# A change to a kernel

A Trainium2 kernel in raw Bass. Each change is traced through the code before it is run; then its result is given, and at the end why.

## The inputs

From the reference program:

~~~python
D_MODEL = 1024
BATCH = 1
SEQ = 256
DEPTH = 1
DEC_BATCH = 1
DEC_SEQ = 64
PAST_LEN = 512
CHUNK = 64
EPS = 1e-6
D_S5 = 512
S5_GROUP = 16
S5_GROUPS = D_S5 // S5_GROUP
S5_STATE = 64
ML_HEADS = 4
ML_HEAD_DIM = 128
D_ML = ML_HEADS * ML_HEAD_DIM
N_EXPERTS = 32
TOP_K = 4
D_FF = 1024
SWIGLU_LIMIT = 7.0
SWIGLU_ALPHA = 1.702
MOE_BLOCK = 128
D_IN = D_S5 + 4 * D_ML + 2 * ML_HEADS + 2 * D_MODEL
kernel_name = 'hybrid_s5_mlstm_moe_stream_step'
~~~

The reference program's inputs, by name, type and shape:

~~~text
x_prompt: float32 [1, 256, 1024]
x_sample: float32 [1, 64, 1024]
state_s5_re: float32 [1, 1, 32, 64]
state_s5_im: float32 [1, 1, 32, 64]
state_ml_C: float32 [1, 1, 4, 128, 128]
state_ml_n: float32 [1, 1, 4, 128]
state_ml_m: float32 [1, 1, 4]
norm_mix: float32 [1, 1024]
w_in: float32 [1, 1024, 4616]
b_ig: float32 [1, 4]
b_fg: float32 [1, 4]
s5_a_re: float32 [1, 32, 64]
s5_a_im: float32 [1, 32, 64]
s5_log_dt: float32 [1, 32]
s5_b_re: float32 [1, 32, 64, 16]
s5_b_im: float32 [1, 32, 64, 16]
s5_c_re: float32 [1, 32, 16, 64]
s5_c_im: float32 [1, 32, 16, 64]
s5_d: float32 [1, 512]
w_s5_glu: float32 [1, 512, 2048]
ml_gn: float32 [1, 512]
w_ml_out: float32 [1, 512, 1024]
w_out: float32 [1, 1024, 1024]
norm_moe: float32 [1, 1024]
w_router: float32 [1, 1024, 32]
b_router: float32 [1, 32]
w_gate_up: float32 [1, 32, 1024, 2048]
b_gate_up: float32 [1, 32, 2048]
w_down: float32 [1, 32, 1024, 1024]
b_down: float32 [1, 32, 1024]
norm_final: float32 [1024]
~~~

## The kernel

This version passes the check below. Parts that the changes do not touch are left out, as marked.

~~~python
from contextlib import ExitStack
import numpy as np
import concourse.bass as bass
from concourse import mybir
P = 128
ALU = mybir.AluOpType
ACT = mybir.ActivationFunctionType
AX_X = mybir.AxisListType.X
F32 = mybir.dt.float32
BF16 = mybir.dt.bfloat16
I32 = mybir.dt.int32
U32 = mybir.dt.uint32
D = 1024
DK = D // P
TP, TS = 256, 64
T = TP + TS
TILES = [(0, 128), (128, 128), (256, 64)]
CH = 64
NC = T // CH
NCP = TP // CH
DS5, S5G, S5C, S5P = 512, 32, 16, 64
NJ = S5G * S5P // P
H, HD = 4, 128
NE, TOPK, FF = 32, 4, 1024
FK = FF // P
SLOT = 64
MAXB = -(-T // SLOT)
EPS = 1e-6
LIMIT, ALPHA = 7.0, 1.702
# ... lines 30 to 37 left out
C_ID, C_TRI, C_ONE, C_SLOT, C_EXP = 0, 128, 256, 384, 512
# ... lines 39 to 41 left out
CHUNK = 2048
GU_CHUNKS, DN_CHUNKS = DK, FK // 2
CHUNKS = GU_CHUNKS + DN_CHUNKS
def shape_constants():
    c = np.zeros((P, C_ALL), np.float32)
    r = np.arange(P)
# ... lines 48 to 54 stand in the diff
    for par in range(2):
# ... lines 56 to 60 left out
def hybrid_stream_step(nc, a, out):
    with ExitStack() as ctx:
        def sb(name, shape, dt=F32):
            return ctx.enter_context(nc.sbuf_tensor(name, shape, dt))
        sems = {}
        def S(name):
            if name not in sems:
                sems[name] = ctx.enter_context(nc.semaphore(name))
            return sems[name]
        class Order:
            def __init__(self, eng, name):
                self.eng, self.sem, self.count = eng, S(name), 0
            def start(self, ins):
                self.count += 1
                ins.then_inc(self.sem, 1)
            def wait(self):
                self.eng.wait_ge(self.sem, self.count)
# ... lines 78 to 81 left out
        m2 = sb("m2", [P, 12288])
        acc = sb("acc", [P, 3, D])
        xnT = sb("xnT", [P, DK, T])
        uT = sb("uT", [P, 4, T])
        oT = sb("oT", [P, 4, T])
# ... lines 87 to 90 left out
        st = sb("st", [P, 24])
        tab = sb("tab", [P, NE, 6])
        sm = sb("sm", [P, 640])
        rm = sb("rm", [H, T])
# ... lines 95 to 101 stand in the diff
        def flat(t):
            n = len(t.shape)
            if n == 2:
                return t[:, :]
            names = " ".join("abcde"[:n - 1])
            return t.rearrange(f"p {names} -> p ({names})")
        def cut(ap, *dims):
            names = "abcde"[:len(dims)]
            return ap.rearrange(f"p ({' '.join(names)}) -> p {' '.join(names)}", **dict(zip(names, dims)))
# ... lines 111 to 113 left out
            def take(self, *dims):
                n = int(np.prod(dims))
                self.at += n
                assert self.at <= self.end
                return cut(self.buf[:, self.at - n:self.at], *dims) if len(dims) > 1 else self.buf[:, self.at - n:self.at]
# ... lines 119 to 143 left out
        prm = w.take(20, P)[0:NJ]
        (A_RE, A_IM, H0R, H0I, DAI, RED, MAG, COS, SIN, FR, FI, X0, X1, X2, DEN, LDT) = range(16)
# ... lines 146 to 149 left out
        gS, gM = gates[:, 0], gates[:, 1]
        wr = cut(m2[:, 0:3 * CHUNK], 3, CHUNK)
        w = Space(m2, 3 * CHUNK)
        xn = w.take(3, D)
        w = Space(m2, 3 * CHUNK)
        ttmp = [w.take(NJ // 2, P), w.take(NJ // 2, P)]
# ... lines 156 to 165 stand in the diff
        hb = w.take(FK, 2, SLOT)
        osb = w.take(2 * 512)
        xeT, sg, hT = w.take(DK, SLOT), w.take(FK, SLOT), w.take(FK, SLOT)
# ... lines 169 to 171 left out
        cur = w.take(6)
# ... lines 173 to 184 stand in the diff
        pcol = w.take(7, NJ)
# ... lines 186 to 193 left out
        msk = w.take(3, NE)
        tk = w.take(NE)
# ... lines 196 to 219 left out
        for g, dmas in enumerate(groups):
            total[g % 3] += 16 * len(dmas)
# ... lines 222 to 230 stand in the diff
        for j in range(NJ + 2):
            if j < NJ:
                plan[S5_AT + j].append(("s5_in", j))
            if j >= 2:
                plan[S5_AT + j].append(("s5_out", j - 2))
        for c in range(NC):
# ... lines 237 to 248 stand in the diff
        block = ctx.enter_context(nc.Block())
        def expert_chunk(eng, c, e):
            dst = ring[:, c * CHUNK:(c + 1) * CHUNK]
            if c < GU_CHUNKS:
                src = a["w_gate_up"][0, bass.ds(e, 1), c * P:(c + 1) * P, :].rearrange("a p n -> p (a n)")
            else:
                k = 2 * (c - GU_CHUNKS)
                src = a["w_down"][0, bass.ds(e, 1), k * P:(k + 2) * P, :].rearrange("a (k p) n -> p (a k) n", p=P)
                dst = cut(dst, 2, D)
            eng.dma_start(dst, src).then_inc(S(f"w_landed{c}"), 16)
        @block.sync
        def _(sp):
            for i, (t0, n) in enumerate(TILES):
                sp.dma_start(acc[0:n, i, :], x_rows[i]).then_inc(S(f"x_landed{i}"), 16)
            sp.dma_start(cst[:, :], a["consts"][:, 0:C_KEEP]).then_inc(S("cst_landed"), 16)
            for g, dmas in enumerate(groups):
                if g >= 3:
                    sp.wait_ge(S("group_used"), g - 2)
                for kk, c0, src in dmas:
                    dst = cut(wr[:, g % 3], kk, CHUNK // kk)[:, :, c0:c0 + src.shape[2]]
                    sp.dma_start(dst, src).then_inc(S(f"slot_landed{g % 3}"), 16)
                if g == 23:
                    sp.wait_ge(S("hT_read"), NC)
                    sp.wait_ge(S("cn_ready"), NC)
# ... lines 273 to 279 stand in the diff
                        expert_chunk(sp, c, 0)
                if g == 26:
# ... lines 282 to 288 stand in the diff
            with sp.Fori(1, NE) as e:
                before = sp.value_load(cum[0:1, bass.ds(e, 1)], min_val=1, max_val=NE * MAXB)
                for c in range(CHUNKS):
                    sp.wait_ge(S("chunks_used"), before * CHUNKS + (c + 1))
                    expert_chunk(sp, c, e)
            for i, (t0, n) in enumerate(TILES):
                sp.wait_ge(S("y_ready"), i + 1)
                sp.dma_start(y_rows[i], acc[0:n, i, :]).then_inc(S("y_stored"), 16)
            sp.wait_ge(S("y_stored"), 48)
        @block.tensor
        def _(pe):
            def turn(dst, src, n):
                return pe.transpose(dst, src, ident[0:n, 0:n])
# ... lines 302 to 314 stand in the diff
                pe.sem_inc(S("group_used"), 1)
            def s5_columns(_):
# ... lines 317 to 320 left out
            def gate_rows(_):
# ... lines 322 to 325 left out
            def biases(_):
# ... lines 327 to 330 left out
            def state_in(_):
# ... lines 332 to 411 left out
            def chunk(c):
# ... lines 413 to 420 left out
                mm.then_inc(S("a_done"), 1)
                if c > 0:
                    if c < NCP:
                        pe.wait_ge(S("cn_ready"), c)
                    state = cn[:, c % 2] if c < NCP else cn0
                    for h in range(H):
                        mm = pe.matmul(two(4, h, CH), qT[:, h, c * CH:(c + 1) * CH], state[:, h, :], start=True, stop=True)
# ... lines 428 to 434 stand in the diff
            def turn_chunk(c):
                pe.wait_ge(S("hn_ready"), c + 1)
                for h in range(H):
# ... lines 438 to 444 stand in the diff
                    turn(psum[:, 6, h * P:(h + 1) * P], cn[:, s, h, 0:HD], P)
                turn(psum[0:H, 7, 0:P], cn[:, s, :, HD], P).then_inc(S("co_done"), 1)
            def s5_out_states(_):
                pe.wait_ge(S("fin_ready"), 2 * NJ)
                pe.wait_ge(S("hT_read"), NC)
# ... lines 450 to 452 left out
            steps = dict(s5_columns=s5_columns, gate_rows=gate_rows, biases=biases, state_in=state_in,
                         c_matrix=c_matrix, b_matrix=b_matrix, row_columns=row_columns, decay_matrix=decay_matrix,
                         s5_in=s5_in, s5_out=s5_out, natural=natural, scores=scores, chunk=chunk, turn=turn_chunk,
                         states_out=states_out, s5_out_states=s5_out_states)
# ... lines 457 to 466 left out
            for j in range(T_GLU):
                project(j, j // 2, DK, xnT, (j % 2) * P)
                if j % 2 == 1:
                    group_used(j)
# ... lines 471 to 485 stand in the diff
                project(j, G_ML + i // 4, 4, oT, (i % 4) * P)
                if i % 4 == 3:
                    group_used(j)
            pe.wait_ge(S("mix_ready"), 8)
            j = T_OUT
# ... lines 491 to 499 stand in the diff
                group_used(j - 1)
            for i, (t0, n) in enumerate(TILES):
                pe.wait_ge(S("xm_ready"), i + 1)
                for k in range(DK):
                    mm = turn(psum[:, 2 + 2 * i + k // 4, (k % 4) * P:(k % 4) * P + n], xm[0:n, i, k * P:(k + 1) * P], n)
                mm.then_inc(S("xmT"), 1)
            pe.wait_ge(S("wrt_landed"), 32)
            for i, (t0, n) in enumerate(TILES):
                pe.wait_ge(S("xmT_ready"), i + 1)
                for k in range(DK):
# ... lines 510 to 513 left out
            for i, (t0, n) in enumerate(TILES):
                for b in range(i + 1):
                    nb = TILES[b][1]
                    before = cst[0:nb, C_TRI:C_TRI + n] if b == i else ones[0:nb, 0:n]
                    pe.matmul(psum[0:n, 4, i * NE:(i + 1) * NE], before, msk[0:nb, b, :], start=(b == 0), stop=(b == i))
            for b in range(3):
# ... lines 520 to 537 stand in the diff
                    for i in range(3):
# ... lines 539 to 541 left out
                mm.then_inc(S("gathered"), 1)
            def combine(g):
                pe.wait_ge(S("osb_ready"), 2 * g + 2)
                pe.wait_ge(S("pt_ready"), g + 1)
                for i, (t0, n) in enumerate(TILES):
                    for hf in range(2):
# ... lines 548 to 554 stand in the diff
                first = pe.value_load(cum[0:1, bass.ds(e, 1)], min_val=0, max_val=NE * MAXB)
                end = pe.value_load(cum[0:1, bass.ds(e + 1, 1)], min_val=1, max_val=NE * MAXB)
                with pe.Fori(first, end) as g:
                    pe.wait_ge(S("xe_ready"), g + 1)
                    pe.wait_ge(S("gus_ready"), 2 * g + 2)
                    for c in range(GU_CHUNKS):
# ... lines 561 to 566 left out
                        mm.then_inc(S("chunks_used"), 1)
                    gather(g + 1)
                    pe.wait_ge(S("gus_ready"), 2 * g + 4)
                    pe.wait_ge(S("osb_ready"), 2 * g + 2)
                    for m in range(FK):
                        mm = turn(psum[:, DN + m // 4, (m % 4) * P:(m % 4 + 1) * P], gus[:, m * P:(m + 1) * P], P)
                        if m % 4 == 3:
                            mm.then_inc(S("turned"), 1)
                    combine(g)
                    pe.wait_ge(S("pw_ready"), g + 1)
# ... lines 577 to 582 stand in the diff
                        for hf in range(2):
# ... lines 584 to 590 stand in the diff
        @block.scalar
        def _(act):
# ... lines 593 to 598 left out
            for n, x in ((A_RE, a["s5_a_re"][0]), (A_IM, a["s5_a_im"][0]), (H0R, a["state_s5_re"][0, 0]), (H0I, a["state_s5_im"][0, 0])):
                act.dma_start(prm[:, n, :], by_tile(x)).then_inc(S("prm_landed"), 16)
# ... lines 601 to 620 left out
            act.dma_start(n0n, a["state_ml_n"][0, 0]).then_inc(S("c0_landed"), 16)
# ... lines 622 to 634 stand in the diff
                act.sem_inc(S(name), 1)
            def gate_rows(_):
# ... lines 637 to 640 left out
                act.sem_inc(S("gate_rows"), 1)
# ... lines 642 to 644 left out
            def biases(_):
                act.wait_ge(S("bgT"), 1)
                nc.scalar.copy(flat(bg[:, :, :, :]), psum[:, 3, :]).then_inc(S("bg_ready"), 1)
            def state_in(_):
# ... lines 649 to 651 left out
            def c_matrix(_):
# ... lines 653 to 702 left out
            for j in range(T_GLU):
# ... lines 704 to 729 left out
                for step, n in plan[j]:
                    if step in steps:
                        steps[step](n)
# ... lines 733 to 754 stand in the diff
                nc.scalar.activation(f8[:, 4:8], t8[:, 0:4], ACT.Exp, bias=f8[:, 8:9], accum_out=f8[:, 9:10]).then_inc(S("top_exp"), 1)
            act.wait_ge(S("cum_ready"), 1)
            with act.Fori(0, NE) as e:
                first = act.value_load(cum[0:1, bass.ds(e, 1)], min_val=0, max_val=NE * MAXB)
                end = act.value_load(cum[0:1, bass.ds(e + 1, 1)], min_val=1, max_val=NE * MAXB)
                with act.Fori(first, end) as g:
                    act.wait_ge(S("chunks_used"), CHUNKS * g + (CHUNKS + GU_CHUNKS))
                    act.wait_ge(S("turned"), 2 * g + 2)
                    for hf in range(2):
                        nc.scalar.copy(gus[:, hf * 512:(hf + 1) * 512], psum[:, GU + hf, :]).then_inc(S("gus_ready"), 1)
                    for hf in range(2):
                        act.wait_ge(S("clamped"), 2 * g + hf + 1)
                        nc.scalar.activation(sg[:, 4 * hf:4 * hf + 4, :], hb[:, 4 * hf:4 * hf + 4, 0, :], ACT.Sigmoid,
                                             scale=ALPHA).then_inc(S("sg_ready"), 1)
                    act.wait_ge(S("chunks_used"), CHUNKS * g + 2 * CHUNKS)
                    act.wait_ge(S("combined"), 6 * g + 6)
# ... lines 771 to 777 stand in the diff
            act.wait_ge(S("states_stored"), 160)
        def angles(eng, do, part):
# ... lines 780 to 798 left out
        def _(pool):
# ... lines 800 to 835 left out
            def chunk(c):
                if c == 0:
                    pool.wait_ge(S("nat_read"), 2 * NC)
# ... lines 839 to 845 left out
            steps = dict(s5_in=s5_in, natural=natural, chunk=chunk)
            for j in range(T_ML):
# ... lines 848 to 884 stand in the diff
                    pool.wait_ge(S("gathered"), g + 1)
                    pool.sem_inc(S("pool_go"), 1)
                    for i in range(3):
# ... lines 888 to 899 stand in the diff
        @block.vector
        def _(dve):
            v = nc.vector
            do = Order(dve, "dve_order")
            def inverse_rms(i, n, k):
                dve.wait_ge(S("ss"), 3 * k + i + 1)
                v.tensor_scalar(st[0:n, 3 + i:4 + i], st[0:n, i:i + 1], 1.0 / D, EPS, ALU.mult, ALU.add).then_inc(S("ms"), 1)
                dve.wait_ge(S("rms"), 3 * k + i + 1)
                do(v.reciprocal(st[0:n, 9 + i:10 + i], st[0:n, 6 + i:7 + i]))
                return st[0:n, 9 + i:10 + i]
            for i, (t0, n) in enumerate(TILES):
                inv = inverse_rms(i, n, 0)
# ... lines 912 to 915 left out
            for i, (t0, n) in enumerate(TILES):
                dve.wait_ge(S("xT"), i + 1)
                src = cut(flat(psum[:, 2 + 2 * i:4 + 2 * i, :]), DK, P)[:, :, 0:n]
# ... lines 919 to 924 left out
            v.tensor_tensor(cut(q(X0), 2, S5P), cut(q(A_RE), 2, S5P), dt, ALU.mult).then_inc(S("dar"), 1)
# ... lines 926 to 931 left out
            do(v.tensor_scalar(q(RED), q(RED), PI_IN, -PI_IN, ALU.min, ALU.max))
# ... lines 933 to 940 stand in the diff
            do(v.tensor_tensor(q(X2), q(A_IM), q(A_IM), ALU.mult))
# ... lines 942 to 953 left out
            def s5_columns(_):
                dve.wait_ge(S("prmT"), 1)
                v.tensor_copy(flat(pcol), psum[:, 2, 0:7 * NJ]).then_inc(S("pcol_ready"), 1)
# ... lines 957 to 963 left out
                for par in range(2):
                    s, c = slice(64 * par, 64 * par + 64), slice(S5C * par, S5C * par + S5C)
# ... lines 966 to 971 stand in the diff
                dve.wait_ge(S("gate_rows"), 1)
# ... lines 973 to 988 left out
            def state_in(_):
                pass
            def decay_matrix(h):
# ... lines 992 to 1032 left out
            def chunk(c):
# ... lines 1034 to 1054 left out
                dve.sem_inc(S("cn_ready"), 1)
# ... lines 1056 to 1074 left out
                do.wait()
                dve.sem_inc(S("hn_ready"), 1)
            def turn(c):
                dve.wait_ge(S("hT_done"), c + 1)
                for h in range(H):
                    o = oT[:, h, c * CH:(c + 1) * CH]
                    do.start(v.scalar_tensor_tensor(out=o, in0=psum[:, 2, h * CH:(h + 1) * CH], scalar=vc[:, 12 + h:13 + h],
# ... lines 1082 to 1088 stand in the diff
                if p == 0:
# ... lines 1090 to 1098 stand in the diff
                        steps[step](n)
                if j >= T_GLU and j % 2 == 1:
                    glu((j - T_GLU) // 2)
            dve.wait_ge(S("glu_done"), 8)
# ... lines 1103 to 1133 stand in the diff
                dve.wait_ge(S("logits"), i + 1)
                do(v.tensor_tensor(lg, psum[0:n, i, 0:NE], brt[0:n, :], ALU.add))
# ... lines 1136 to 1139 left out
                dve.sem_inc(S("top_ready"), 1)
                m = msk[0:n, i, :]
                do(v.tensor_scalar(m, exps[0:n, :], f8[:, 0:1], None, ALU.is_equal))
# ... lines 1143 to 1149 stand in the diff
                do(v.reciprocal(f8[:, 10:11], f8[:, 9:10]))
                do(v.tensor_scalar(f8[:, 11:15], f8[:, 4:8], f8[:, 10:11], None, ALU.mult))
                for k in range(TOPK):
                    dst = tk[0:n, :] if k else lg
# ... lines 1154 to 1182 stand in the diff
            def add(g, k):
                i, hf = k // 2, k % 2
                n = TILES[i][1]
                dve.wait_ge(S("combined"), 6 * g + (k + 1))
                x = acc[0:n, i, hf * 512:(hf + 1) * 512]
                v.tensor_tensor(x, x, psum[0:n, CB + hf, :], ALU.add).then_inc(S("added"), 1)
            x_columns(0)
            with dve.Fori(0, NE) as e:
                first = dve.value_load(cum[0:1, bass.ds(e, 1)], min_val=0, max_val=NE * MAXB)
                end = dve.value_load(cum[0:1, bass.ds(e + 1, 1)], min_val=1, max_val=NE * MAXB)
                with dve.Fori(first, end) as g:
# ... lines 1194 to 1203 left out
                    for hf in range(2):
                        m4 = slice(4 * hf, 4 * hf + 4)
                        add(g, hf)
                        dve.wait_ge(S("sg_ready"), 2 * g + (hf + 1))
                        v.tensor_tensor(sg[:, m4], hb[:, m4, 0, :], sg[:, m4], ALU.mult).then_inc(S("swished"), 1)
                        dve.wait_ge(S("swished"), 2 * g + (hf + 1))
                        dve.wait_ge(S("up_clamped"), 2 * g + (hf + 1))
# ... lines 1211 to 1213 left out
                        add(g, k)
# ... lines 1215 to 1226 stand in the diff
_INS = ["x_prompt", "x_sample", "state_s5_re", "state_s5_im", "state_ml_C", "state_ml_n", "state_ml_m",
# ... lines 1228 to 1247 left out
~~~

## The check

Each version is built for the chip and then run in the instruction-level simulator with its race detector on. The run must end, and the outputs must be finite and agree with the reference within bounds. A version can fail by a data race, a semaphore race, a deadlock, NaN or inf, wrong values, a read of memory that it has not written, or a refusal by the build. The simulator fills memory that was never written with NaN and refuses most reads of bytes that still belong to an earlier tile. The race detector takes semaphore waits and drains, with what follows from them, as order. Queue order serves between TensorE's matmuls and transposes, except in the row-tile case below; on another engine it does not order a compute instruction's write after an earlier compute instruction's read, whatever the distance. It also counts as data races, when nothing orders them, two engines on one PSUM bank and 32-partition quadrant, reads included; two matmuls from different row tiles of one tiling mode into one bank and quadrant; and two Pool instructions in which different Q7 cores both read or both write the same 16 partitions, the cores being counted from each operand's start partition. A wait on an engine's compute instruction covers its earlier compute instructions. Most reads of SBUF or PSUM bytes last written under another tensor's name are refused, padding included.

## Change 1, to the kernel above

~~~diff
--- before.py
+++ after.py
@@ -48,7 +48,7 @@
     c[:, C_ID:C_ID + P] = np.eye(P)
     c[:, C_TRI:C_TRI + P] = r[:, None] < r[None, :]
     c[:, C_ONE:C_ONE + P] = 1.0
-    c[:, C_SLOT:C_SLOT + P] = (r % SLOT)[None, :]
+    c[:, C_SLOT:C_SLOT + P] = (r % SLOT + 1)[None, :]
     c[:, C_EXP:C_EXP + NE] = np.arange(NE)[None, :]
     s = np.arange(CH)
     c[:CH, C_CAUSAL:C_CAUSAL + CH] = np.where(s[:, None] <= s[None, :], 0.0, -1e30)
@@ -95,7 +95,7 @@
         cum = sb("cum", [1, NE + 1], I32)
         cumf = sb("cumf", [1, 4, NE + 1])
         psum = ctx.enter_context(nc.psum_tensor("psum", [P, 8, 512], F32))
-        PJ = [psum[:, 0], psum[:, 1]]
+        PJ = [psum[:, 0], psum[:, 1], psum[:, 4], psum[:, 5]]
         GU, DN, XB, PTB, CB = 0, 2, 4, 5, 6
         ident = cst[:, C_ID:C_ID + P]
         ones = cst[:, C_ONE:C_ONE + P]
@@ -156,10 +156,11 @@
         btmp2 = w.take(4, NJ, S5C)
         w = Space(m2, 3 * CHUNK)
         kn = w.take(NC, H, HD)[0:CH]
+        WT_AT = w.at
         wt = w.take(H, NC, CH)[0:CH]
         cn = w.take(2, H, HD + 1)
         cn0 = w.take(H, HD + 1)
-        gtmp = m2[:, m2.shape[1] - T:]
+        gtmp = [m2[:, m2.shape[1] - T:], m2[:, WT_AT:WT_AT + T]]
         vn = cut(flat(acc[:, :, :])[0:CH, 0:NC * H * (HD + 1)], NC, H, HD + 1)
         w = Space(m2, 0, 3 * CHUNK)
         gus = w.take(2 * 512)
@@ -173,12 +174,14 @@
         w = Space(m2, 3 * CHUNK)
         parts = cut(w.take(3 * 3 * D // 2).bitcast(BF16), 3, 3, D)
         nmb = w.take(D)
-        square1 = cut(m2[:, CHUNK:CHUNK + 3 * D], 3, D)
+        rest = cut(m2[:, CHUNK:CHUNK + 3 * D], 3, D)
         square2 = cut(m2[:, 0:3 * D], 3, D)
         nfb = flat(uT[:, :, :])[:, 0:D]
+        bdn = flat(oT[:, :, :])[0:3 * NE, 0:D]
         w = Space(flat(gates[:, :, :, :]))
         xm = w.take(3, D)
-        bdn, gT = w.take(D)[0:NE], w.take(T)[0:NE]
+        bd3 = cut(w.take(D // 2).bitcast(BF16), 1, D)[0:3 * NE, 0]
+        sel = cut(w.take(NE * SLOT // 2).bitcast(BF16), NE, SLOT)[0:3 * NE]
         wrt = w.take(DK, NE)
         brt = w.take(NE)
         w = Space(sm)
@@ -222,9 +225,11 @@
             landed.append(total[g % 3])
         G_IN, G_GLU, G_ML, G_OUT = 0, 18, 22, 24
         T_GLU, T_ML, T_OUT = 36, 52, 60
-        S5_AT, ML_AT = 9, 28
+        def bank(j):
+            return PJ[j % 2] if j < T_GLU else PJ[j % 4]
+        S5_AT, ML_AT = 9, 27
         plan = {j: [] for j in range(T_ML)}
-        for j, step in ((2, "s5_columns"), (3, "gate_rows"), (4, "biases"), (4, "state_in"), (5, "c_matrix"),
+        for j, step in ((2, "s5_columns"), (3, "gate_rows"), (3, "tables"), (4, "biases"), (4, "state_in"), (5, "c_matrix"),
                         (6, "b_matrix"), (7, "row_columns")):
             plan[j].append((step, 0))
         plan[8] += [("decay_matrix", h) for h in range(H)]
@@ -237,12 +242,10 @@
             plan[17 + c].append(("natural", c))
         for h in range(H):
             plan[22 + h].append(("scores", h))
-        for c in range(NCP):
+        for c in range(NC):
             plan[ML_AT + 2 * c].append(("chunk", c))
             plan[ML_AT + 2 * c + 2].append(("turn", c))
-        plan[36] += [("states_out", 0)]
-        plan[37] += [("chunk", NCP)]
-        plan[39] += [("turn", NCP)]
+        plan[38] += [("states_out", 0)]
         plan[40] += [("states_out", 1), ("s5_out_states", 0)]
         for j in plan:
             plan[j].sort(key=lambda s: s[0] == "chunk")
@@ -273,7 +276,11 @@
                     sp.wait_ge(S("co_read"), 4)
                     for i, (t0, n) in enumerate(TILES):
                         sp.dma_start(acc[0:n, i, :], x_rows[i]).then_inc(S("res_landed"), 16)
-                    sp.dma_start(nmb, a["norm_moe"][0:1, :].to_broadcast([P, D])).then_inc(S("nmb_landed"), 16)
+                    sp.dma_start(nmb, a["norm_moe"][0:1, :].to_broadcast([P, D])).then_inc(S("res_landed"), 16)
+                if g == 25:
+                    sp.wait_ge(S("pj_done"), T_OUT)
+                    for q in range(3):
+                        sp.dma_start(bdn[q * NE:(q + 1) * NE, :], a["b_down"][0]).then_inc(S("bdn_landed"), 16)
                 if g >= 24:
                     sp.wait_ge(S("states_stored"), 160)
                     for c in range((g - 24) * 3, (g - 23) * 3):
@@ -282,7 +289,6 @@
                     sp.wait_ge(S("mix_ready"), 8)
                     sp.dma_start(wrt, a["w_router"][0].rearrange("(k p) e -> p k e", p=P)).then_inc(S("wrt_landed"), 16)
                     sp.dma_start(brt, a["b_router"][0:1, :].to_broadcast([P, NE])).then_inc(S("wrt_landed"), 16)
-                    sp.dma_start(bdn, a["b_down"][0]).then_inc(S("bdn_landed"), 16)
             sp.wait_ge(S("pj_done"), 72)
             sp.dma_start(nfb, a["norm_final"].rearrange("(a d) -> a d", a=1).to_broadcast([P, D])).then_inc(S("nfb_landed"), 16)
             sp.wait_ge(S("cum_ready"), 1)
@@ -302,13 +308,15 @@
             def head(h, n):
                 c = C_HEAD - C_KEEP + h * P
                 return cst2[0:H, c:c + n]
+            def last_read(j):
+                return j // 2 if j < T_GLU + 2 else j // 2 - 1
             def project(j, g, kk, rhs, col):
                 pe.wait_ge(S(f"slot_landed{g % 3}"), landed[g])
                 if j >= 2:
-                    pe.wait_ge(S(f"pj_free{j % 2}"), j // 2)
+                    pe.wait_ge(S(f"pj_free{j % 2}"), last_read(j))
                 w = cut(wr[:, g % 3], kk, CHUNK // kk)
                 for k in range(kk):
-                    mm = pe.matmul(PJ[j % 2][:, 0:T], w[:, k, col:col + P], rhs[:, k, :], start=(k == 0), stop=(k == kk - 1))
+                    mm = pe.matmul(bank(j)[:, 0:T], w[:, k, col:col + P], rhs[:, k, :], start=(k == 0), stop=(k == kk - 1))
                 mm.then_inc(S("pj_done"), 1)
             def group_used(j):
                 pe.wait_ge(S("pj_done"), j + 1)
@@ -428,7 +436,7 @@
                     mm.then_inc(S("b_done"), 1)
                 pe.wait_ge(S("vw_ready"), c + 1)
                 if c == NCP:
-                    pe.wait_ge(S("co_read"), 2)
+                    pe.wait_ge(S("cn_ready"), c)
                 for h in range(H):
                     mm = pe.matmul(two(6, h, P), kn[:, c, h, :], vw[:, h, :], start=True, stop=True)
                 mm.then_inc(S("u_done"), 1)
@@ -438,7 +446,7 @@
                     mm = turn(psum[:, 2, h * CH:(h + 1) * CH], hn[:, h, :], CH)
                 mm.then_inc(S("hT_done"), 1)
             def states_out(s):
-                pe.wait_ge(S("cn_ready"), NCP + s)
+                pe.wait_ge(S("cn_ready"), NC)
                 if s == 1:
                     pe.wait_ge(S("co_read"), 2)
                 for h in range(H):
@@ -471,15 +479,19 @@
                 if j == 2:
                     pe.wait_ge(S("cst2_landed"), 16)
                 for step, i in plan[j]:
-                    steps[step](i)
+                    if step in steps:
+                        steps[step](i)
             pe.wait_ge(S("gelu_ready"), 4)
             for i in range(16):
                 j = T_GLU + i
+                if i == 2:
+                    pe.wait_ge(S("cn_ready"), NC)
                 project(j, G_GLU + i // 4, 4, uT, (i % 4 // 2) * P + (i % 2) * 256)
                 if i % 4 == 3:
                     group_used(j)
                 for step, n in plan[j]:
-                    steps[step](n)
+                    if step in steps:
+                        steps[step](n)
             pe.wait_ge(S("hT_read"), NC)
             for i in range(8):
                 j = T_ML + i
@@ -491,9 +503,9 @@
             for g in range(G_OUT, G_OUT + 4):
                 pe.wait_ge(S(f"slot_landed{g % 3}"), landed[g])
                 for i, (t0, n) in enumerate(TILES):
-                    pe.wait_ge(S(f"pj_free{j % 2}"), j // 2)
+                    pe.wait_ge(S(f"pj_free{j % 2}"), last_read(j))
                     for k in range(DK):
-                        mm = pe.matmul(PJ[j % 2][0:n, 0:256], gS[:, k, t0:t0 + n], cut(wr[:, g % 3], DK, 256)[:, k, :],
+                        mm = pe.matmul(bank(j)[0:n, 0:256], gS[:, k, t0:t0 + n], cut(wr[:, g % 3], DK, 256)[:, k, :],
                                        start=(k == 0), stop=(k == DK - 1))
                     mm.then_inc(S("pj_done"), 1)
                     j += 1
@@ -520,18 +532,6 @@
                 nb = TILES[b][1]
                 mm = pe.matmul(psum[0:1, 3, 0:NE], ones[0:nb, 0:1], msk[0:nb, b, :], start=(b == 0), stop=(b == 2))
             mm.then_inc(S("ranks"), 1)
-            pe.wait_ge(S("tab_ready"), 3)
-            for i, (t0, n) in enumerate(TILES):
-                mm = turn(psum[0:NE, 5, t0:t0 + n], tab[0:n, :, 3 + i], n)
-            mm.then_inc(S("gTp"), 1)
-            pe.wait_ge(S("gT_ready"), 1)
-            pe.wait_ge(S("bdn_landed"), 16)
-            for i, (t0, n) in enumerate(TILES):
-                for hf in range(2):
-                    if i > 0:
-                        pe.wait_ge(S("bias_added"), 2 * i + hf - 1)
-                    pe.matmul(psum[0:n, 6 + hf, :], gT[:, t0:t0 + n], bdn[:, hf * 512:(hf + 1) * 512],
-                              start=True, stop=True).then_inc(S("bias_mm"), 1)
             def gather(g):
                 pe.wait_ge(S("p_ready"), g + 1)
                 for k in range(DK):
@@ -548,7 +548,8 @@
                         pe.wait_ge(S("added"), 6 * g + 2 * i + hf + 1)
                         pe.matmul(psum[0:n, CB + hf, :], pt[:, t0:t0 + n], osb[:, hf * 512:(hf + 1) * 512],
                                   start=True, stop=True).then_inc(S("combined"), 1)
-            pe.wait_ge(S("parts_ready"), 3)
+            pe.wait_ge(S("sel_ready"), 3)
+            pe.wait_ge(S("parts_ready"), 4)
             gather(0)
             pe.wait_ge(S("cum_ready"), 1)
             with pe.Fori(0, NE) as e:
@@ -577,6 +578,9 @@
                     for i, (t0, n) in enumerate(TILES):
                         mm = turn(psum[:, PTB, t0:t0 + n], pw[0:n, i, :], n)
                     mm.then_inc(S("pt_done"), 1)
+                    for hf in range(2):
+                        pe.matmul(psum[0:SLOT, DN + hf, :], sel[:, bass.ds(e, 1), :].rearrange("p o s -> p (o s)"),
+                                  bd3[:, hf * 512:(hf + 1) * 512], start=True, stop=False, skip_group_check=True)
                     pe.wait_ge(S("hT_ready"), 2 * g + 2)
                     for c in range(DN_CHUNKS):
                         pe.wait_ge(S(f"w_landed{GU_CHUNKS + c}"), 16 * e + 16)
@@ -584,7 +588,7 @@
                             for k in range(2):
                                 base = (GU_CHUNKS + c) * CHUNK + k * D + hf * 512
                                 mm = pe.matmul(psum[64 * k:64 * k + 64, DN + hf, :], hT[:, 2 * c + k, :], ring[:, base:base + 512],
-                                               start=(c == 0), stop=(c == DN_CHUNKS - 1))
+                                               start=(c == 0 and k == 1), stop=(c == DN_CHUNKS - 1), skip_group_check=True)
                         mm.then_inc(S("chunks_used"), 1)
             blocks = pe.value_load(cum[0:1, NE:NE + 1], min_val=1, max_val=NE * MAXB)
             combine(blocks)
@@ -622,13 +626,13 @@
             act.wait_ge(S("prm_landed"), 80)
             nc.scalar.activation(prm[:, LDT, 2:4], prm[:, LDT, 0:2], ACT.Exp).then_inc(S("dt_ready"), 1)
             act.wait_ge(S("dar"), 1)
-            nc.scalar.activation(prm[:, MAG, :], prm[:, X0, :], ACT.Exp).then_inc(S("mag"), 1)
+            nc.scalar.activation(prm[:, MAG, :], prm[:, X0, :], ACT.Exp).then_inc(S("sincos"), 1)
             act.wait_ge(S("reduced"), 1)
             nc.scalar.activation(prm[:, SIN, :], prm[:, RED, :], ACT.Sin).then_inc(S("sincos"), 1)
             nc.scalar.activation(prm[:, COS, :], prm[:, X2, :], ACT.Sin).then_inc(S("sincos"), 1)
             def evac(j, dst, func=ACT.Copy, scale=1.0):
                 act.wait_ge(S("pj_done"), j + 1)
-                nc.scalar.activation(dst, PJ[j % 2][:, 0:T], func, scale=scale).then_inc(S(f"pj_free{j % 2}"), 1)
+                nc.scalar.activation(dst, bank(j)[:, 0:T], func, scale=scale).then_inc(S(f"pj_free{j % 2}"), 1)
             def publish(j, name):
                 act.wait_ge(S("pj_free0"), j // 2 + 1)
                 act.wait_ge(S("pj_free1"), (j + 1) // 2)
@@ -733,22 +737,32 @@
             for i in range(16):
                 j = T_GLU + i
                 if i % 2 == 1:
-                    if i > 1:
-                        act.wait_ge(S("glu_done"), i // 2)
-                    evac(j, gtmp, ACT.Sigmoid)
+                    if i == 3:
+                        act.wait_ge(S("a_done"), NC)
+                    if i > 3:
+                        act.wait_ge(S("glu_done"), i // 2 - 1)
+                    evac(j, gtmp[i // 2 % 2], ACT.Sigmoid)
                 for step, n in plan[j]:
                     if step in steps:
                         steps[step](n)
+            act.wait_ge(S("mix_ready"), 8)
+            for q in range(3):
+                r32 = slice(q * NE, (q + 1) * NE)
+                nc.scalar.copy(sel[r32], ident[r32, r32][:, :, None].to_broadcast([NE, NE, SLOT])).then_inc(S("sel_ready"), 1)
+            def middle(i, n):
+                act.wait_ge(S("rest"), i + 1)
+                nc.scalar.copy(parts[0:n, 1, i, :], rest[0:n, i, :]).then_inc(S("mid_ready"), 1)
+            act.wait_ge(S("zeros_set"), 1)
             for i, (t0, n) in enumerate(TILES):
                 act.wait_ge(S("x1_ready"), i + 1)
-                nc.scalar.activation(square1[0:n, i, :], acc[0:n, i, :], ACT.Square, accum_out=st[0:n, i:i + 1]).then_inc(S("ss"), 1)
+                nc.scalar.activation(rest[0:n, i, :], acc[0:n, i, :], ACT.Square, accum_out=st[0:n, i:i + 1]).then_inc(S("ss"), 1)
                 act.wait_ge(S("ms"), 4 + i)
                 nc.scalar.activation(st[0:n, 6 + i:7 + i], st[0:n, 3 + i:4 + i], ACT.Sqrt).then_inc(S("rms"), 1)
-            for i, (t0, n) in enumerate(TILES):
                 act.wait_ge(S("xm_ready"), i + 1)
-                nc.scalar.copy(parts[0:n, 0, i, :], xm[0:n, i, :]).then_inc(S("rounded"), 1)
-                act.wait_ge(S("rest"), i + 1)
-                nc.scalar.copy(parts[0:n, 1, i, :], gus[0:n, :]).then_inc(S("rounded"), 1)
+                nc.scalar.copy(parts[0:n, 0, i, :], xm[0:n, i, :]).then_inc(S("hi_ready"), 1)
+                if i > 0:
+                    middle(i - 1, P)
+            middle(2, TS)
             for i, (t0, n) in enumerate(TILES):
                 act.wait_ge(S("top_ready"), i + 1)
                 _, t8, _, f8 = (x[0:n] for x in top[i])
@@ -771,7 +785,7 @@
                     for hf in range(2):
                         nc.scalar.copy(osb[:, hf * 512:(hf + 1) * 512], psum[:, DN + hf, :]).then_inc(S("osb_ready"), 1)
             for i, (t0, n) in enumerate(TILES):
-                act.wait_ge(S("acc_ready"), 1)
+                act.wait_ge(S("acc_ready"), i + 1)
                 nc.scalar.activation(square2[0:n, i, :], acc[0:n, i, :], ACT.Square, accum_out=st[0:n, i:i + 1]).then_inc(S("ss"), 1)
                 act.wait_ge(S("ms"), 7 + i)
                 nc.scalar.activation(st[0:n, 6 + i:7 + i], st[0:n, 3 + i:4 + i], ACT.Sqrt).then_inc(S("rms"), 1)
@@ -848,37 +862,43 @@
                 for step, n in plan[j]:
                     if step in steps:
                         steps[step](n)
-            pool.wait_ge(S("group_used"), 28)
             pool.wait_ge(S("cn_ready"), NC)
             pool.wait_ge(S("hT_read"), NC)
             pool.wait_ge(S("co_read"), 4)
+            pool.wait_ge(S("mix_ready"), 8)
             for q in range(3):
                 do(nc.gpsimd.memset(parts[64:128, q, 2, :], 0.0))
-            do(nc.gpsimd.memset(tab[:, :, 0:3], -1.0))
-            do(nc.gpsimd.memset(tab[:, :, 3:6], 0.0))
-            pool.sem_inc(S("tab_set"), 1)
-            for i, (t0, n) in enumerate(TILES):
-                pool.wait_ge(S("rounded"), 2 * i + 1)
-                nc.gpsimd.tensor_tensor(gus[0:n, :], xm[0:n, i, :], parts[0:n, 0, i, :], ALU.subtract).then_inc(S("rest"), 1)
-                pool.wait_ge(S("rounded"), 2 * i + 2)
-                do(nc.gpsimd.tensor_tensor(gus[0:n, :], gus[0:n, :], parts[0:n, 1, i, :], ALU.subtract))
-                do(nc.gpsimd.tensor_copy(parts[0:n, 2, i, :], gus[0:n, :]))
-                pool.sem_inc(S("parts_ready"), 1)
+            pool.sem_inc(S("zeros_set"), 1)
+            do(nc.gpsimd.memset(tab[:, :, :], 0.0))
+            pool.sem_inc(S("zeros_set"), 1)
+            pool.wait_ge(S("bdn_landed"), 48)
+            do(nc.gpsimd.tensor_copy(bd3, bdn))
+            for q in (1, 2):
+                for part in range(1, q + 1):
+                    r32 = slice(q * NE, (q + 1) * NE)
+                    do(nc.gpsimd.tensor_tensor(bdn[r32], bdn[r32], bd3[r32], ALU.subtract))
+                    do(nc.gpsimd.tensor_copy(bd3[r32], bdn[r32]))
+            pool.sem_inc(S("parts_ready"), 1)
+            for i, (t0, n) in enumerate(TILES):
+                pool.wait_ge(S("mid_ready"), i + 1)
+                nc.gpsimd.tensor_tensor(parts[0:n, 2, i, :], rest[0:n, i, :], parts[0:n, 1, i, :], ALU.subtract).then_inc(S("parts_ready"), 1)
+            pool.wait_ge(S("parts_ready"), 4)
+            pool.wait_ge(S("group_used"), 28)
             do(nc.gpsimd.memset(osb, 0.0))
             do(nc.gpsimd.memset(pt, 0.0))
             pool.sem_inc(S("osb_ready"), 2)
             pool.sem_inc(S("pt_ready"), 1)
             pool.sem_inc(S("cur_set"), 1)
-            for name, n in (("added", 2), ("gus_ready", 2), ("turned", 2), ("gathered", 1), ("pt_done", 1), ("chunks_used", CHUNKS)):
+            for name, n in (("added", 2), ("gus_ready", 2), ("turned", 2), ("gathered", 1), ("pt_done", 1), ("pool_pw", 3), ("chunks_used", CHUNKS)):
                 pool.sem_inc(S(name), n)
-            pool.wait_ge(S("tab_ready"), 3)
             pool.wait_ge(S("cum_ready"), 1)
+            pool.wait_ge(S("slots_ready"), 1)
             with pool.Fori(0, NE) as e:
                 first = pool.value_load(cum[0:1, bass.ds(e, 1)], min_val=0, max_val=NE * MAXB)
                 end = pool.value_load(cum[0:1, bass.ds(e + 1, 1)], min_val=1, max_val=NE * MAXB)
                 pool.wait_ge(S("cur_set"), first + e + 1)
                 pool.sem_inc(S("pool_go"), 1)
-                nc.gpsimd.tensor_copy(cur, tab[:, bass.ds(e, 1), :].rearrange("p a b -> p (a b)")).then_inc(S("cur_set"), 1)
+                nc.gpsimd.tensor_copy(cur[:, 0:3], tab[:, bass.ds(e, 1), 0:3].rearrange("p a b -> p (a b)")).then_inc(S("cur_set"), 1)
                 with pool.Fori(first, end) as g:
                     ts = nc.gpsimd.tensor_scalar
                     pool.wait_ge(S("cur_set"), g + e + 2)
@@ -888,12 +908,17 @@
                         ts(pb[:, i, :], cst[:, C_SLOT:C_SLOT + SLOT], cur[:, i:i + 1], None, ALU.is_equal).then_inc(S("pool_p"), 1)
                     pool.wait_ge(S("pool_p"), 3 * g + 3)
                     pool.sem_inc(S("p_ready"), 1)
+                    pool.wait_ge(S("gates_tab"), 1)
+                    pool.wait_ge(S("pool_pw"), 3 * g + 3)
+                    pool.sem_inc(S("pool_go"), 1)
+                    nc.gpsimd.tensor_copy(cur[:, 3:6], tab[:, bass.ds(e, 1), 3:6].rearrange("p a b -> p (a b)")).then_inc(S("gates_in"), 1)
+                    pool.wait_ge(S("gates_in"), g + 1)
                     pool.wait_ge(S("pt_done"), g + 1)
                     pool.sem_inc(S("pool_go"), 1)
                     for i in range(3):
                         ts(pw[:, i, :], cst[:, C_SLOT:C_SLOT + P], cur[:, i:i + 1], cur[:, 3 + i:4 + i],
                            ALU.is_equal, ALU.mult).then_inc(S("pool_pw"), 1)
-                    pool.wait_ge(S("pool_pw"), 3 * g + 3)
+                    pool.wait_ge(S("pool_pw"), 3 * g + 6)
                     pool.sem_inc(S("pw_ready"), 1)
                     ts(cur[:, 0:3], cur[:, 0:3], float(SLOT), None, ALU.subtract).then_inc(S("cur_set"), 1)
             pool.sem_inc(S("p_ready"), 1)
@@ -933,8 +958,7 @@
             do(v.scalar_tensor_tensor(out=q(X2), in0=q(RED), scalar=-1.0, in1=q(RED), op0=ALU.mult, op1=ALU.min))
             do(v.tensor_scalar(q(X2), q(X2), TWO_PI / 4, None, ALU.add))
             dve.sem_inc(S("reduced"), 1)
-            dve.wait_ge(S("sincos"), 2)
-            dve.wait_ge(S("mag"), 1)
+            dve.wait_ge(S("sincos"), 3)
             do(v.tensor_tensor(q(X0), q(MAG), q(COS), ALU.mult))
             do(v.tensor_tensor(q(X1), q(MAG), q(SIN), ALU.mult))
             do(v.tensor_tensor(q(DEN), q(A_RE), q(A_RE), ALU.mult))
@@ -966,6 +990,7 @@
                     do(v.tensor_tensor(bpad[s, 0, :, c], btmp2[s, 0], btmp2[s, 1], ALU.subtract))
                     do(v.tensor_tensor(bpad[s, 1, :, c], btmp2[s, 2], btmp2[s, 3], ALU.add))
                 dve.sem_inc(S("bpad_ready"), 1)
+            def tables(_):
                 angles(v, do, 0)
                 dve.sem_inc(S("table_ready"), 1)
             def gate_rows(_):
@@ -1082,7 +1107,7 @@
                                                     in1=o, op0=ALU.mult, op1=ALU.mult))
                 do.wait()
                 dve.sem_inc(S("hT_read"), 1)
-            steps = dict(s5_columns=s5_columns, gate_rows=gate_rows, decay_matrix=decay_matrix,
+            steps = dict(s5_columns=s5_columns, gate_rows=gate_rows, tables=tables, decay_matrix=decay_matrix,
                          s5_in=s5_in, s5_out=s5_out, scores=scores, chunk=chunk, turn=turn)
             def glu(p):
                 j = T_GLU + 2 * p
@@ -1090,9 +1115,10 @@
                     dve.wait_ge(S("gates_ready"), 1)
                 dve.wait_ge(S("pj_done"), j + 1)
                 dve.wait_ge(S("pj_free1"), j // 2 + 1)
-                v.tensor_tensor(gtmp, PJ[0][:, 0:T], gtmp, ALU.mult).then_inc(S("pj_free0"), 1)
+                sg_ = gtmp[p % 2]
+                v.tensor_tensor(sg_, bank(j)[:, 0:T], sg_, ALU.mult).then_inc(S("pj_free0"), 1)
                 dve.wait_ge(S("pj_free0"), j // 2 + 1)
-                v.tensor_tensor(gS[:, p, :], gS[:, p, :], gtmp, ALU.mult).then_inc(S("glu_done"), 1)
+                v.tensor_tensor(gS[:, p, :], gS[:, p, :], sg_, ALU.mult).then_inc(S("glu_done"), 1)
             for j in range(T_ML):
                 for step, n in plan[j]:
                     if step in steps:
@@ -1103,31 +1129,38 @@
             for i in range(DK):
                 j = T_ML + i
                 dve.wait_ge(S("pj_done"), j + 1)
-                if i > 0:
-                    dve.wait_ge(S("mix_ready"), i)
-                v.tensor_tensor(gtmp, PJ[j % 2][:, 0:T], gM[:, i, :], ALU.mult).then_inc(S(f"pj_free{j % 2}"), 1)
+                if i > 1:
+                    dve.wait_ge(S("mix_ready"), i - 1)
+                v.tensor_tensor(gtmp[i % 2], bank(j)[:, 0:T], gM[:, i, :], ALU.mult).then_inc(S(f"pj_free{j % 2}"), 1)
                 dve.wait_ge(S(f"pj_free{j % 2}"), j // 2 + 1)
-                v.tensor_tensor(gS[:, i, :], gS[:, i, :], gtmp, ALU.add).then_inc(S("mix_ready"), 1)
-            dve.wait_ge(S("res_landed"), 48)
+                v.tensor_tensor(gS[:, i, :], gS[:, i, :], gtmp[i % 2], ALU.add).then_inc(S("mix_ready"), 1)
+            dve.wait_ge(S("res_landed"), 64)
+            def first_rest(i, n):
+                dve.wait_ge(S("hi_ready"), i + 1)
+                v.tensor_tensor(rest[0:n, i, :], xm[0:n, i, :], parts[0:n, 0, i, :], ALU.subtract).then_inc(S("rest"), 1)
             for gg in range(4):
                 for i, (t0, n) in enumerate(TILES):
                     j = T_OUT + 3 * gg + i
                     dve.wait_ge(S("pj_done"), j + 1)
                     x = acc[0:n, i, 256 * gg:256 * gg + 256]
-                    v.tensor_tensor(x, x, PJ[j % 2][0:n, 0:256], ALU.add).then_inc(S(f"pj_free{j % 2}"), 1)
+                    v.tensor_tensor(x, x, bank(j)[0:n, 0:256], ALU.add).then_inc(S(f"pj_free{j % 2}"), 1)
                     dve.wait_ge(S(f"pj_free{j % 2}"), j // 2 + 1)
                     if gg == 3:
                         dve.sem_inc(S("x1_ready"), 1)
-            dve.wait_ge(S("nmb_landed"), 16)
-            for i, (t0, n) in enumerate(TILES):
-                inv = inverse_rms(i, n, 1)
-                v.scalar_tensor_tensor(out=xm[0:n, i, :], in0=acc[0:n, i, :], scalar=inv, in1=nmb[0:n, :],
-                                       op0=ALU.mult, op1=ALU.mult).then_inc(S("xm_ready"), 1)
+                        inv = inverse_rms(i, n, 1)
+                        if i == 0:
+                            dve.wait_ge(S("group_used"), 28)
+                        v.scalar_tensor_tensor(out=xm[0:n, i, :], in0=acc[0:n, i, :], scalar=inv, in1=nmb[0:n, :],
+                                               op0=ALU.mult, op1=ALU.mult).then_inc(S("xm_ready"), 1)
+                        if i > 0:
+                            first_rest(i - 1, P)
             for i, (t0, n) in enumerate(TILES):
                 dve.wait_ge(S("xmT"), i + 1)
                 src = cut(flat(psum[:, 2 + 2 * i:4 + 2 * i, :]), DK, P)[:, :, 0:n]
                 v.tensor_copy(xnT[:, :, t0:t0 + n], src).then_inc(S("xmT_ready"), 1)
+            first_rest(2, TS)
             exps = cst[:, C_EXP:C_EXP + NE]
+            do(v.memset(cumf[:, 2, 0:1], 0.0))
             dve.wait_ge(S("wrt_landed"), 32)
             for i, (t0, n) in enumerate(TILES):
                 lg, t8, i8, f8 = (x[0:n] for x in top[i])
@@ -1143,7 +1176,21 @@
                 for k in range(1, TOPK):
                     do(v.scalar_tensor_tensor(out=m, in0=exps[0:n, :], scalar=f8[:, k:k + 1], in1=m, op0=ALU.is_equal, op1=ALU.add))
                 dve.sem_inc(S("mask_ready"), 1)
-            dve.wait_ge(S("tab_set"), 1)
+            dve.wait_ge(S("ranks"), 1)
+            cnt = psum[0:1, 3, 0:NE]
+            do(v.tensor_scalar(cumf[:, 0, 1:], cnt, float(SLOT), 1.0, ALU.is_gt, ALU.add))
+            for b in range(2, MAXB):
+                do(v.scalar_tensor_tensor(out=cumf[:, (b - 1) % 2, 1:], in0=cnt, scalar=float(b * SLOT), in1=cumf[:, b % 2, 1:],
+                                          op0=ALU.is_gt, op1=ALU.add))
+            do(v.tensor_tensor_scan(cumf[:, 2, 1:], ones[0:1, 0:NE], cumf[:, (MAXB - 2) % 2, 1:], 0.0, ALU.mult, ALU.add))
+            do(v.tensor_copy(cum[:, :], cumf[:, 2, :]))
+            dve.sem_inc(S("cum_ready"), 1)
+            dve.wait_ge(S("zeros_set"), 2)
+            for i, (t0, n) in enumerate(TILES):
+                do.start(v.scalar_tensor_tensor(out=tab[0:n, :, i], in0=psum[0:n, 4, i * NE:(i + 1) * NE], scalar=1.0, in1=msk[0:n, i, :],
+                                                op0=ALU.add, op1=ALU.mult))
+            do.wait()
+            dve.sem_inc(S("slots_ready"), 1)
             for i, (t0, n) in enumerate(TILES):
                 lg, t8, i8, f8 = (x[0:n] for x in top[i])
                 dve.wait_ge(S("top_exp"), i + 1)
@@ -1154,29 +1201,7 @@
                     do(v.tensor_scalar(dst, exps[0:n, :], f8[:, k:k + 1], f8[:, 11 + k:12 + k], ALU.is_equal, ALU.mult))
                     if k:
                         do(v.tensor_tensor(lg if k < TOPK - 1 else tab[0:n, :, 3 + i], lg, tk[0:n, :], ALU.add))
-            dve.wait_ge(S("ranks"), 1)
-            cnt = psum[0:1, 3, 0:NE]
-            do(v.tensor_scalar(cumf[:, 0, 1:], cnt, float(SLOT), 1.0, ALU.is_gt, ALU.add))
-            for b in range(2, MAXB):
-                do(v.scalar_tensor_tensor(out=cumf[:, (b - 1) % 2, 1:], in0=cnt, scalar=float(b * SLOT), in1=cumf[:, b % 2, 1:],
-                                          op0=ALU.is_gt, op1=ALU.add))
-            do(v.memset(cumf[:, 2, 0:1], 0.0))
-            do(v.tensor_tensor_scan(cumf[:, 2, 1:], ones[0:1, 0:NE], cumf[:, (MAXB - 2) % 2, 1:], 0.0, ALU.mult, ALU.add))
-            do(v.tensor_copy(cum[:, :], cumf[:, 2, :]))
-            dve.sem_inc(S("cum_ready"), 1)
-            for i, (t0, n) in enumerate(TILES):
-                do(v.scalar_tensor_tensor(out=tk[0:n, :], in0=psum[0:n, 4, i * NE:(i + 1) * NE], scalar=1.0, in1=msk[0:n, i, :],
-                                          op0=ALU.add, op1=ALU.mult))
-                do(v.tensor_scalar(tab[0:n, :, i], tk[0:n, :], 1.0, None, ALU.subtract))
-                dve.sem_inc(S("tab_ready"), 1)
-            dve.wait_ge(S("gTp"), 1)
-            v.tensor_copy(gT, psum[0:NE, 5, 0:T]).then_inc(S("gT_ready"), 1)
-            for i, (t0, n) in enumerate(TILES):
-                for hf in range(2):
-                    dve.wait_ge(S("bias_mm"), 2 * i + hf + 1)
-                    x = acc[0:n, i, hf * 512:(hf + 1) * 512]
-                    v.tensor_tensor(x, x, psum[0:n, 6 + hf, :], ALU.add).then_inc(S("bias_added"), 1)
-            dve.wait_ge(S("bias_added"), 6)
+            dve.sem_inc(S("gates_tab"), 1)
             def x_columns(g):
                 dve.wait_ge(S("gathered"), g + 2)
                 v.tensor_copy(flat(xeT), psum[:, XB, :]).then_inc(S("xe_ready"), 1)
@@ -1215,12 +1240,16 @@
                     dve.wait_ge(S("pt_done"), g + 2)
                     v.tensor_copy(pt, psum[:, PTB, 0:T]).then_inc(S("pt_ready"), 1)
             blocks = dve.value_load(cum[0:1, NE:NE + 1], min_val=1, max_val=NE * MAXB)
-            for k in range(6):
-                add(blocks, k)
-            dve.wait_ge(S("added"), 6 * blocks + 8)
-            dve.sem_inc(S("acc_ready"), 1)
             dve.wait_ge(S("nfb_landed"), 16)
-            for i, (t0, n) in enumerate(TILES):
+            def last_adds(i):
+                add(blocks, 2 * i)
+                add(blocks, 2 * i + 1)
+                dve.wait_ge(S("added"), 6 * blocks + (2 * i + 4))
+                dve.sem_inc(S("acc_ready"), 1)
+            last_adds(0)
+            for i, (t0, n) in enumerate(TILES):
+                if i < 2:
+                    last_adds(i + 1)
                 inv = inverse_rms(i, n, 2)
                 v.scalar_tensor_tensor(out=acc[0:n, i, :], in0=acc[0:n, i, :], scalar=inv, in1=nfb[0:n, :],
                                        op0=ALU.mult, op1=ALU.mult).then_inc(S("y_ready"), 1)
~~~

### Trace

**Step 1. The hunks in order.**
- C_SLOT holds 1..64 instead of 0..63.
- PJ grows to banks 0, 1, 4, 5.
- gtmp becomes two buffers, the second over wt.
- square1 becomes rest. bdn moves to oT as three copies. bd3 and sel are new bf16 views in gates.
- bank(j) is added. ML_AT is 27, every chunk uses the same spacing, and states_out moves to 38. "tables" becomes its own step.
- SP: nmb joins res_landed, and bdn loads at g == 25.
- PE: last_read and bank(j) are used, chunk 4 waits on cn_ready, states_out waits on NC, and cn_ready is waited for before j = 38. The bias matmuls go, and sel/bd3 matmuls open each DN group.
- ACT: mag becomes sincos. evac uses bank(j). gtmp alternates. sel copies are added, the hi and mid parts now signal hi_ready and mid_ready, and acc_ready is counted per tile.
- Pool: zeros, the bd3 split, the third part, and cur loaded in halves.
- DVE: tables, glu and mix on two buffers. Norm work moves inside the last output group. cum comes earlier, the table is stored as rank+1, and the last adds are split per tile.

**Step 2. Do the four projection banks recycle correctly?** `return j // 2 if j < T_GLU + 2 else j // 2 - 1`. At j = 36 (bank 0) the wait is pj_free0 >= 18, which is the read of j = 34. At j = 37 (bank 1) it is pj_free1 >= 18, the read of 35. At j = 38 the bank is 4, whose previous users are the chunk products. `if i == 2: pe.wait_ge(S("cn_ready"), NC)` stands before it. At j = 40 (bank 0) the wait is 19, so 36 has been read. At j = 54 (bank 4) it is 26, so 50 has been read. At j = 71 (bank 5) it is pj_free1 >= 34, so 67 has been read. Projection against projection is ordered.

**Step 3. Can cn_ready >= 5 before j = 38 deadlock?** Chunks stand at 27, 29, 31, 33 and 35. PE issues chunk 4 at j = 35, and DVE runs its own at 35, before glu. Chunk 4 waits cn_ready >= 4, which chunk 3 supplies. No cycle is visible in the printed lines.

**Step 4. gtmp.** ACT fills gtmp[1] first at i = 3, after `act.wait_ge(S("a_done"), NC)`. The operands of that matmul are left out. At i = 5 gtmp[0] is refilled after glu_done >= 1, its last reader. At i = 15, gtmp[1] waits for 6, and p = 5 was its last user. The mix loop starts after glu_done 8. i = 2 waits for mix_ready 1, which is the read of gtmp[0]. This alternation closes.

**Step 5. rest, bdn, bd3, sel.** rest is m2 columns 2048 to 5119, in weight slots 1 and 2. Groups 25 and 26 are finished there when x1_ready reaches 1, since that needs j = 69, which belongs to group 27. bdn in oT waits pj_done >= 60, and oT's last projection is j = 59. That wait sits at g = 25, while j = 59 needs only groups up to 23, so it is reachable. gates holds 3072 + 512 + 1024 + 256 + 32 = 4896 of 5120 columns. bd3 and sel begin above 2560, in gM, and both writers wait for mix_ready 8.

**Step 6. The output projections, run by hand.** For gg = 3 the tiles are j = 69, 70, 71. Since 69 % 4 = 1, the bank is 1. 70 % 4 = 2 gives bank 4, and 71 % 4 = 3 gives bank 5. DVE now does, within tile i of gg = 3: wait pj_done j+1, add from bank(j), x1_ready, inverse_rms, then the scaled write with `.then_inc(S("xm_ready"), 1)`, then first_rest(i - 1). So xm_ready reaches 2 in iteration i = 1, before iteration i = 2 issues `v.tensor_tensor(x, x, bank(j)[0:n, 0:256], ALU.add)` for j = 71 on bank 5.

**Step 7. What does PE do on xm_ready 2?** After group_used it runs `pe.wait_ge(S("xm_ready"), i + 1)` and transposes into `psum[:, 2 + 2 * i + k // 4, ...]`.
- i = 0 uses banks 2 and 3, which no output projection uses.
- i = 1 uses bank 4 for k = 0..3 and bank 5 for k = 4..7. Bank 4 was read at j = 70 before xm_ready 2, so it is covered.
- Bank 5 still holds the j = 71 result for the 64 rows of tile 2.
- i = 2 uses banks 6 and 7 and waits for xm_ready 3.

Is some other wait between? The printed loop has only the xm_ready wait. group_used(71) waits on pj_done, PE's own completion, and says nothing of DVE's read. The pj_free1 count for 71 is awaited by no PE instruction before the transposes. On DVE the read lies behind first_rest(0), which waits for hi_ready and streams 1024 columns, so PE has time to arrive first. In the version before, all xm_ready increments followed every projection read, and that order has been removed.

**Step 8. Consequence.** PE writes bank 5, partitions 0 to 127, columns 0 to 511, with nothing ordering it against DVE's read of partitions 0 to 63, columns 0 to 255. The Trainium skill's PSUM page says a TensorE write and a VectorE read on the same bank and quadrant at once raise PSUM_COLLISION, and asks for a semaphore guard by bank and quadrant. If the transposes land first, tile 2's last 256 residual columns are wrong as well.

**Step 9. The remaining places.** Slot values: tab holds rank+1 or 0, cst holds 1..64, and cur loses 64 per block, so matches are the same as before and zeros never match. The bias group: start=True over partitions 0 to 63 clears two quadrants, k = 0 accumulates, and k = 1 starts partitions 64 to 127 alone. That agrees with the skill's zero region on trn2. cur[:, 3:6] is rewritten after pool_pw 3g + 3 (preset 3), its last readers. last_adds posts acc_ready per tile after the matching added count of 6·blocks + 2i + 4, given the preset of 2.

**Step 10. Weighing.** The unguarded bank 5 is in fully printed code and comes before any expert work. No schedule supplies an order between the two accesses, so the race detector should name it before any comparison of values. The other new accesses traced show no printed fault, and the gtmp[1] overlay rests partly on omitted lines. The forecast is a data race between the tile 1 transposes and the DVE read of j = 71.

Verdict before the run: it fails with a data race (chance of passing: 4 in 100).

### Result

The version failed with a data race.

~~~text
PsumBankConflict: PSUM bank conflict (core 0): PE WRITE(psum) and the earlier DVE READ(psum) both use PSUM bank 5, partitions 0-31, and nothing orders them: the earlier instruction is DVE instruction #469 and engine PE is only synchronized with DVE instructions through #467.
Prior Instruction I-3550 : DVE TensorTensor wait:S[pj_done]>=72 out=[dt.float32@acc_set+2816:[[3072, 64], [1, 256]]] in=[dt.float32@acc_set+2816:[[3072, 64], [1, 256]], dt.float32@psum_set+2560:[[4096, 64], [1, 256]]] op=AluOpType.add  update:S[pj_free1]++1
Current Instruction I-1380 :  PE Matmult out=[dt.float32@psum_set+2560:[[4096, 128], [1, 128]]] in=[dt.float32@cst_set:[[544, 128], [1, 128]], dt.float32@gates_set+1536:[[5120, 128], [1, 128]]] start_tensor_calc=True stop_tensor_calc=True is_transpose=True tile_size=(128, 128) tile_position=(0, 0) 
~~~

## Trying a fix

Steps 6 to 8 found it. I-3550 is the DVE add of j = 71 (`pj_done` 72), and I-1380, at `psum_set+2560`, is tile 1's k = 4 transpose. PE needs that add's `pj_free1` count, 71 // 2 + 1 = 36, before writing bank 5.

~~~diff
--- before.py
+++ after.py
@@ -513,4 +513,6 @@
             for i, (t0, n) in enumerate(TILES):
                 pe.wait_ge(S("xm_ready"), i + 1)
+                if i == 1:
+                    pe.wait_ge(S("pj_free1"), j // 2)
                 for k in range(DK):
                     mm = turn(psum[:, 2 + 2 * i + k // 4, (k % 4) * P:(k % 4) * P + n], xm[0:n, i, k * P:(k + 1) * P], n)
~~~

After the output loop `j` is 72, so PE waits for `pj_free1` 36, the increment carried by the DVE read of j = 71. Bank 4's read of j = 70 already precedes `xm_ready` 2. DVE reaches j = 71 through `hi_ready` and `pj_done` 72, neither of which needs tile 1's transposes, so no cycle arises. The remaining risk is a later fault in the expert loop, where several lines are left out. Chance of passing: 80 in 100.

The patched version passed the check.

The run confirms the wait on `pj_free1` 36 and shows no second fault in the simulator; the patched version was not run on a chip. The patch cures the fault by ordering the writes after the read. It gives up any overlap of tile 1's transposes with the j = 71 add, bank 4's included, though a wait just before k = 4 would also guard bank 5. The change's other hunks were not tested alone.

## Why change 1 failed

Two engines on one PSUM bank and quadrant need an order, whatever the addresses. The rule comes from the message and from the PSUM page of the Trainium skill. The same transposes stand in the first kernel: there the output projections used banks 0 and 1, and every `xm_ready` followed all their reads.

A run on a chip could go wrong too. That page reports a collision error and wrong reads when the accesses overlap, and an early transpose would overwrite the sums.

The trace in hindsight. The forecast was right, and steps 6 and 7 decided it. Step 4 rested on left-out operands behind `a_done`, and step 2 on left-out reads of the chunk products in bank 4. The failing run does not settle the doubt over the second `gtmp` buffer. The patched version keeps that overlay and passed in the simulator.

To carry over. When results move to other PSUM banks or a consumer's signal is posted earlier, check for each consumer write which reads of that bank and quadrant precede the exact semaphore values it waits for, including reads belonging to a later tile.
